# A change to a kernel

A Trainium2 kernel in raw Bass. Each change is traced through the code before it is run; then its result is given, and at the end why.

## The inputs

From the reference program:

~~~python
D_MODEL = 2048
BATCH = 1
SEQ = 256
DEPTH = 2
CHUNK = 64
N_MIXERS = 2
Q_BLOCK = 128
MLA_HEADS = 16
QK_NOPE = 128
QK_ROPE = 64
V_HEAD = 128
Q_LORA = 512
KV_LORA = 512
ROPE_THETA = 10000.0
MLA_QK = QK_NOPE + QK_ROPE
MLA_WIDTH = MLA_HEADS * V_HEAD
MLA_IN = Q_LORA + KV_LORA + QK_ROPE + MLA_WIDTH
ML_HEADS = 8
ML_QK = 128
ML_V = 256
ML_QK_WIDTH = ML_HEADS * ML_QK
ML_WIDTH = ML_HEADS * ML_V
CONV_W = 4
ML_IN = 2 * ML_QK_WIDTH + 2 * ML_WIDTH + 2 * ML_HEADS + ML_WIDTH
ALPHA = (2 * DEPTH) ** 0.25
BETA = (8 * DEPTH) ** -0.25
EPS = 1e-6
DEPTH_2 = 1
HEAD_DIM = 128
N_HEADS_A = D_MODEL // 256
N_KV_A = max(1, N_HEADS_A // 4)
N_HEADS_B = D_MODEL // 256
GRID_W = 64
NA_ROWS = 8
NA_COLS = 16
ROPE_AXIS_DIM = HEAD_DIM // 2
D_FF = -(-(8 * D_MODEL) // (3 * 256)) * 256
NORM_EPS = 1e-6
D_IN = sum(IN_SPLITS)
_drawn_inputs = setup_inputs
def setup_inputs(seed=0):
    out = dict(first_inputs(seed))
    for name, value in second_inputs(seed + 1).items():
        if name != "x":
            out[name + "_2"] = value
    return out
def setup_inputs(seed=0):
    import zlib
    import numpy as np
    out = dict(_drawn_inputs(seed))
    spreads = {}
    factors = {'mla_q_norm': 8.0,
     'mla_kv_norm': 8.0,
     'ml_conv_b': 8.0,
     'ml_head_norm': 8.0,
     'b_ada_2': 3.21,
     'norm1_w_2': 8.0,
     'q_norm_w_2': 8.0,
     'k_norm_w_2': 8.0,
     'nat_rpb_2': 8.0,
     'norm2_w_2': 3.644}
    for name, (base, spread) in spreads.items():
        noise = np.random.default_rng([zlib.crc32(name.encode()), seed]).standard_normal(out[name].shape)
        drawn = base * np.exp(spread * noise) if base else spread * noise
        out[name] = __import__('jax').numpy.asarray(drawn.astype(out[name].dtype))
    for name, factor in factors.items():
        out[name] = (out[name] * factor).astype(out[name].dtype)
    return out
~~~

## The kernel

This version passes the check below. Parts that the changes do not touch are left out, as marked.

~~~python
from contextlib import ExitStack
import concourse.bass as bass
from concourse import mybir
import numpy as np
ALU = mybir.AluOpType
ACT = mybir.ActivationFunctionType
AX_X = mybir.AxisListType.X
F32 = mybir.dt.float32
F32R = mybir.dt.float32r
I32 = mybir.dt.int32
P = 128
SEQ = 256
TOK = SEQ // P
D = 2048
KD = D // P
COLS = 1024
HALF = 512
RING = 4
# ... lines 19 to 26 left out
N_A, N_KV, HD = 8, 2, 128
GRID_W, NA_COLS, REL_R, REL_C = 64, 16, 6, 31
# ... lines 29 to 33 left out
for _name, _n in (("q_norm", 4), ("kv_norm", 4), ("ln_w0", 16), ("ln_b0", 16), ("head_norm", 16), ("conv_w", 64),
                  ("conv_b", 16), ("norm1", 16), ("norm2", 16), ("c", 16)):
# ... lines 36 to 38 left out
for _name, _n in (("ident", 128), ("inv_freq", 32), ("causal", 256), ("window", 64), ("toeplitz", 191),
                  ("cos", 128), ("sin", 128), ("select", 1024)):
# ... lines 41 to 56 left out
B_VB = B_KB + 16
B_MERGE = B_VB + 16
B_WO = B_MERGE + 96
B_FFN = B_WO + 32
B_DOWN = B_FFN + 16 * FFN_PASSES
TURN_PLAN = (
    "c:dve z0:act kr:act krt@0:act z1@1:act cT:split8 krT:act qn0@1:act qn1:act qr:act kn0:dve kn1:act qrT:dve "
    "v0:act v1:act mo0@1:dve mo1:dve "
# ... lines 65 to 71 stand in the diff
LAST_IN_GROUP = {}
FREED = {}
SPLIT_BASE = {}
_total = {"act": 0, "dve": 0, "split": 0, "taps": 0, "product": 0}
_group, _last = 1, {0: None, 1: None}
for _entry in TURN_PLAN:
    _name, _who = _entry.split(":")
    _name, _, _at = _name.partition("@")
# ... lines 80 to 90 left out
for _n, _name in enumerate(("mv0", "mv1", "mo_0", "mo_1", "mz0", "mz1")):
    LAST_BLOCK[_name] = B_VOZ + 16 * (_n + 1)
for _name, _end in (("ga0", 16), ("ga1", 32), ("gb0", 48), ("gb1", 64), ("oa0", 72), ("ob0", 80), ("oa1", 88),
                    ("ob1", 96)):
    LAST_BLOCK[_name] = B_MERGE + _end
for _p in range(FFN_PASSES):
    LAST_BLOCK[f"ffn{_p}"] = B_FFN + 16 * (_p + 1)
BANKS_BEFORE = {_name: 4 * _n for _n, _name in enumerate(
    ("cT", "x1Ta", "x1Tb", "yTa", "yTb", "hTa", "hTb", "mTa", "mTb", "h2Ta", "h2Tb"))}
TURN_COUNT = {}
for _name in GROUP:
    if _name not in LAST_BLOCK and _name not in BANKS_BEFORE:
# ... lines 103 to 114 stand in the diff
    K = 1024
    BASE = 16512
    with ExitStack() as ctx:
        def at(name, kb, shape, dt=F32):
            return nc.alloc_sbuf_tensor_at(name, shape, dt, offset=BASE + int(kb * K))
        def sem(name):
            return ctx.enter_context(nc.semaphore(name))
        raw = at("raw", 0, [P, RING, COLS])
        hi = at("hi", 16, [P, RING, COLS], F32R)
        lo = at("lo", 32, [P, RING, COLS], F32R)
        XH = at("XH", 48, [P, KD, SEQ], F32R)
        XL = at("XL", 64, [P, KD, SEQ], F32R)
        X = at("X", 80, [P, TOK, D])
# ... lines 128 to 162 left out
        qa_tok = at("qa_tok", 128, [P, TOK, N_A, HD])
        yaL = at("yaL", 128, [P, N_A, SEQ], F32R)
        g_row = at("g_row", 136, [P, D])
        qaT = at("qaT", 144, [P, N_A, SEQ])
        yaH = at("yaH", 144, [P, N_A, SEQ], F32R)
        qbT = at("qbT", 152, [P, N_A, SEQ])
        ybH = at("ybH", 152, [P, N_A, SEQ], F32R)
# ... lines 170 to 183 stand in the diff
        xsq = at("xsq", 64, [P, 2 * TOK, COLS])
        g2_row = at("g2_row", 96, [P, D])
        final_row = at("final_row", 56, [P, D])
        tmp = at("tmp", 200, [P, COLS])
        ident = at("ident", 204, [P, P])
# ... lines 189 to 200 left out
        nmax2 = at("nmax2", 206.96875, [P, 32])
        rsum2 = at("rsum2", 207.09375, [P, 32])
        rinv2 = at("rinv2", 207.21875, [P, 32])
# ... lines 204 to 235 left out
        ps = ctx.enter_context(nc.psum_tensor("ps", [P, 8 * HALF], F32))
        w_landed = [sem(f"w_landed{i}") for i in range(RING)]
        hi_ready, lo_ready = sem("hi_ready"), sem("lo_ready")
        block_done = sem("block_done")
        tiles_turned = sem("tiles_turned")
        turn_done = sem("turn_done")
        tile_split = sem("tile_split")
        taps_done = sem("taps_done")
        product_done = sem("product_done")
        freed_sem = {"act": sem("act_freed"), "dve": sem("dve_freed"), "split": tile_split, "taps": taps_done,
                     "product": product_done}
        ada_landed = [sem(f"ada_landed{i}") for i in range(RING)]
        ada_used = sem("ada_used")
        acc_zero = sem("acc_zero")
        bias_landed = [sem(f"bias_landed{i}") for i in range(4)]
        s_dve, s_act = sem("s_dve"), sem("s_act")
        events = {}
        def ev(name):
            if name not in events:
                events[name] = sem("e_" + name)
            return events[name]
# ... lines 257 to 265 stand in the diff
            o = PACK[name][0] + k
            return pk[:, o:o + 1]
        def complete(name):
# ... lines 269 to 273 left out
        def T(name, tok, w=COLS):
            g = grp(name) + tok * 2 * HALF
            return ps[:, g:g + w]
        def landed(n, j):
            two = max(0, min(n + 1, B_DOWN) - B_FFN)
            two = (two + RING - 1 - j) // RING if two > 0 else 0
            return 16 * (n // RING + 1 + two)
# ... lines 281 to 285 left out
        flat = "p a b -> p (a b)"
        block = ctx.enter_context(nc.Block())
        @block.sync
        def _(sp):
            def rows(w, k):
                return w[bass.ds(k * P, P), :] if not isinstance(k, int) else w[k * P:(k + 1) * P, :]
            def stream(n0, nb, source):
# ... lines 293 to 300 left out
                with sp.Fori(first, nb // RING) as g:
                    for j in range(RING):
                        dst, src = source(RING * g + j, j)
                        sp.wait_ge(lo_ready, n0 + RING * g + j - RING + 1)
# ... lines 305 to 369 left out
        def _(pool):
# ... lines 371 to 449 left out
        def _(act):
            own = [0]
            def link(ins):
                own[0] += 1
                ins.then_inc(s_act, 1)
                act.wait_ge(s_act, own[0])
            def hi_block(n, j, count):
                act.wait_ge(w_landed[j], count)
                if not isinstance(n, int) or n >= RING:
                    act.wait_ge(block_done, n - RING + 1)
                nc.scalar.copy(hi[:, j, :], raw[:, j, :]).then_inc(hi_ready, 1)
            def first4(n0):
                for j in range(RING):
                    hi_block(n0 + j, j, landed(n0 + j, j))
# ... lines 464 to 468 left out
            def rest(n0, nb, g0=1):
                c0 = landed(n0, 0)
                with act.Fori(g0, nb // RING) as g:
                    for j in range(RING):
                        hi_block(RING * g + (n0 + j), j, 16 * g + c0)
            def rest_blocks(n0, b0, b1, before=lambda b: None):
                for b in range(b0, b1):
                    before(b)
                    hi_block(n0 + b, b % RING, landed(n0 + b, b % RING))
# ... lines 478 to 482 left out
            def each_tok(name, dst, func=None, scale=1.0, width=COLS, src=lambda ap: ap):
                turn(name)
                for tok in range(TOK):
                    if func is not None:
                        ins = nc.scalar.activation(dst(tok), src(T(name, tok, width)), func)
                    elif scale != 1.0:
                        ins = nc.scalar.mul(dst(tok), src(T(name, tok, width)), scale)
                    else:
                        ins = nc.scalar.copy(dst(tok), src(T(name, tok, width)))
                ins.then_inc(freed_sem["act"], 1)
# ... lines 493 to 511 left out
            def half_squares(q, event, scratch):
                for tok in range(TOK):
                    act.wait_ge(ev(event), 2 * q + tok + 1)
                    nc.scalar.activation(scratch(tok, q), X[:, tok, q * COLS:(q + 1) * COLS], ACT.Square,
                                         accum_out=ss[:, 2 * q + tok:2 * q + tok + 1]).then_inc(ev("x_squares"), 1)
            def rms_tile(n, squares):
                act.wait_ge(ev("x_squares"), squares)
                act.wait_ge(ev("rms"), n)
                nc.scalar.mul(h_norm[:, 1, :], X[:, 1, :], ry[:, 1:2]).then_inc(ev("h_normed"), 1)
            def attention(S, units, pr, prT, nm, rs, keys, H):
                for i in range(units + 6):
# ... lines 523 to 529 stand in the diff
                        nc.scalar.copy(prT[:, u % 2, 0:nk], ps[:, b:b + nk]).then_inc(S["copied"], 1)
                    if i < units:
                        u = i
                        nk = keys(u)
# ... lines 534 to 545 stand in the diff
                if q == 0:
                    first4(B_C)
            act.wait_ge(ev("pack"), 16)
            nc.scalar.activation(c_act[:, :], pk[:, PACK["c"][0]:PACK["c"][0] + 16], ACT.Silu).then_inc(ev("c_act"), 1)
# ... lines 550 to 555 left out
            for i in range(4):
                if i >= 2:
                    act.wait_ge(ev("c_squares"), i - 1)
                nc.scalar.activation(tmp[:, (i % 2) * HALF:(i % 2 + 1) * HALF], ps[:, g + i * HALF:g + (i + 1) * HALF],
                                     ACT.Square, accum_out=ss[:, i:i + 1]).then_inc(ev("c_squares"), 1)
            act.wait_ge(ev("small1"), 16)
            nc.scalar.copy(small_hi[:, :, :], small_raw[:, :, :]).then_inc(ev("small_hi"), 1)
# ... lines 563 to 566 left out
            nc.scalar.copy(krf[:, :], ps[0:ROPE, grp("kr"):grp("kr") + SEQ]).then_inc(freed_sem["act"], 1)
# ... lines 568 to 599 left out
            nc.scalar.activation(X[:, 1, :], X[:, 1, :], ACT.Identity, scale=ry[:, 1:2], bias=shift_col[:, :]) \
              .then_inc(ev("normed"), 1)
            operand_full(("x1Ta", "x1Tb"), "x1_full", lambda k: col("ln_w0", k), lambda k: col("ln_b0", k))
            rest(B_CONV, 16)
            def conv_before(q):
                g = grp(("mlq", "mlk")[q])
                def do(b):
                    for k in range(2 * (b - 4), 2 * (b - 4) + 2) if b < 8 else ():
                        f = 8 * q + k
                        nc.scalar.activation(conv_tmp[:, k, :], ps[:, g + k * SEQ:g + (k + 1) * SEQ], ACT.Identity,
                                             scale=col("conv_w", 3 * 16 + f), bias=col("conv_b", f)) \
                          .then_inc(ev("last_tap"), 1)
                    if 7 <= b < 15:
                        act.wait_ge(taps_done, 8 * q + b - 6)
                        nc.scalar.activation(qkT[:, b - 7, q, :], conv_tmp[:, b - 7, :], ACT.Silu).then_inc(ev("qk"), 1)
# ... lines 615 to 619 left out
            nc.scalar.copy(small_hi[:, :, 0:40], small_raw[:, :, 0:40]).then_inc(ev("small_hi"), 1)
# ... lines 621 to 630 left out
            nc.scalar.activation(ge[:, :], ge[:, :], ACT.Ln, bias=1.0).then_inc(ev("log1p"), 1)
            rest(B_VOZ + 16, 16)
            act.wait_ge(ev("stabiliser"), 1)
            nc.scalar.activation(gF[:, :], gF[:, :], ACT.Exp, scale=-1.0).then_inc(ev("exp_m"), 1)
# ... lines 635 to 642 left out
            def heads_before(b):
                if b >= 6 and (b - 6) % 4 == 0:
                    h = (b - 6) // 4
                    act.wait_ge(M2["arg"], h + 1)
                    nc.scalar.activation(decay[:, h % 2, :], decay[:, h % 2, :], ACT.Exp).then_inc(M2["exp"], 1)
                if b >= 9 and (b - 9) % 4 == 0:
                    h = (b - 9) // 4
                    for tok in range(TOK):
# ... lines 651 to 654 left out
                        nc.scalar.activation(tmp[:, (u % 4) * ML_V:(u % 4 + 1) * ML_V], h_tok[:, h, tok, :], ACT.Square,
                                             accum_out=ss[:, u:u + 1]).then_inc(M2["sq"], 1)
# ... lines 657 to 661 left out
            for name, k0, b0, b1 in (("yTa", 0, 3, 8), ("yTb", 8, 8, 16)):
                for k in range(8):
# ... lines 664 to 666 left out
                    nc.scalar.mul(XH[:, k0 + k, :], ps[:, o:o + SEQ], col("head_norm", k0 + k)).then_inc(M2["hi"], 1)
# ... lines 668 to 672 left out
            nc.scalar.copy(toep_r[:, :], toep[:, :]).then_inc(ev("toep_r"), 1)
            act.wait_ge(ev("rel"), 64)
            nc.scalar.copy(rel_parts[:, :, :], rel[:, :, :]).then_inc(ev("rel_hi"), 1)
# ... lines 676 to 700 left out
            whole("qb", qbT[:, :, :].rearrange(flat), HD_SCALE)
            rest(B_KB, 16)
            first4(B_VB)
            whole("kb", kbT[:, :, :].rearrange(flat))
            rest(B_VB, 16)
            first3(B_MERGE)
            each_tok("vb", lambda t: vb_tok[:, t, :])
# ... lines 708 to 722 stand in the diff
            first4(B_WO)
            for name in ("mTa", "mTb"):
                g = grp(name)
                for k in range(4):
                    k0 = (8 if name == "mTb" else 0) + 2 * k
                    bank_turned(name, k)
                    nc.scalar.copy(XH[:, k0:k0 + 2, :].rearrange(flat), ps[:, g + k * HALF:g + (k + 1) * HALF]) \
# ... lines 730 to 751 left out
            def ffn_out(p, parity):
# ... lines 753 to 759 left out
                nc.scalar.copy(dst, tmp[:, :].rearrange("p (k t) -> p k t", k=4)).then_inc(ev("ffn_hi"), 1)
# ... lines 761 to 783 left out
        def _(dve):
# ... lines 785 to 791 left out
            def link(ins):
                after(mark(ins))
            def lo_block(n, j):
                dve.wait_ge(hi_ready, n + 1)
                nc.vector.tensor_tensor(lo[:, j, :], raw[:, j, :], hi[:, j, :].bitcast(F32), ALU.subtract) \
                  .then_inc(lo_ready, 1)
            def ada_block(u, k):
# ... lines 799 to 805 left out
                nc.vector.scalar_tensor_tensor(out=acc, in0=ada_raw[:, m % RING, :], scalar=c_act[:, k:k + 1], in1=acc,
                                               op0=ALU.mult, op1=ALU.add).then_inc(ada_used, 1)
            def first4(n0):
                for j in range(RING):
                    lo_block(n0 + j, j)
# ... lines 811 to 813 left out
            def rest(n0, nb, name=None, hooks=(), g0=1):
                if name not in ADA_BESIDE and not hooks:
                    with dve.Fori(g0, nb // RING) as g:
                        for j in range(RING):
                            lo_block(RING * g + (n0 + j), j)
                    return
                rest_blocks(n0, RING, nb, nb, name, hooks)
            def rest_blocks(n0, b0, b1, nb, name=None, hooks=(), before=lambda b: None, beside=None):
                name, start = beside or (name, 0)
                nb -= start
                count = ADA_BESIDE.get(name, 0)
                for b in range(b0, b1):
                    before(b)
                    lo_block(n0 + b, b % RING)
                    done = b - start - RING
                    for m in range(count * done // (nb - RING), count * (done + 1) // (nb - RING)):
                        ada_block((ADA_FIRST[name] + m) // KD, (ADA_FIRST[name] + m) % KD)
                    if done < len(hooks):
                        hooks[done]()
# ... lines 833 to 882 left out
            def split_operand(first, event):
                for k in range(0, KD, 2):
                    src = tmp[:, (k % 4) * SEQ:(k % 4 + 2) * SEQ]
                    h, l = (m[:, k:k + 2, :].rearrange(flat) for m in (XH, XL))
                    dve.wait_ge(ev(event), k // 2 + 1)
                    link(nc.vector.tensor_copy(h, src))
                    nc.vector.tensor_tensor(l, src, h.bitcast(F32), ALU.subtract).then_inc(tile_split, 1)
            def attention(S, units, nm, rs, ri, yt, keys, prepare, gate, H, L):
                inverse = {}
                for i in range(units + 6):
# ... lines 893 to 899 stand in the diff
                          .then_inc(S["maxed"], 1)
                    if 1 <= i <= units:
                        u = i - 1
                        dve.wait_ge(S["exped"], u + 1)
                        mark(nc.vector.reciprocal(ri[:, u:u + 1], rs[:, u:u + 1]))
# ... lines 905 to 911 stand in the diff
                            dve.wait_ge(S["backed"], (u - 4) // 2 + 1)
                        if gate is None:
                            ins = nc.vector.tensor_scalar(yt[:, u % 4, :], ps[:, b:b + P], ri[:, u:u + 1], None,
                                                          ALU.mult)
                        else:
                            ins = nc.vector.scalar_tensor_tensor(out=yt[:, u % 4, :], in0=ps[:, b:b + P],
                                                                 scalar=ri[:, u:u + 1], in1=gate(u), op0=ALU.mult,
                                                                 op1=ALU.mult)
                        ins.then_inc(S["scaled"], 1)
# ... lines 921 to 927 stand in the diff
            nc.vector.memset(ones[:, :], 1.0).then_inc(ev("ones"), 1)
            for q in range(4):
                dve.wait_ge(ev("x_hi"), q + 1)
                nc.vector.tensor_tensor(XL[:, 4 * q:4 * q + 4, :], xT_raw[:, 4 * q:4 * q + 4, :],
                                        XH[:, 4 * q:4 * q + 4, :].bitcast(F32), ALU.subtract).then_inc(ev("x_lo"), 1)
# ... lines 933 to 972 left out
            nc.vector.tensor_tensor(small_lo[:, :, :], small_raw[:, :, :], small_hi[:, :, :].bitcast(F32),
                                    ALU.subtract).then_inc(ev("small_lo"), 1)
# ... lines 975 to 1031 left out
            nc.vector.tensor_scalar(X[:, 0, :], X[:, 0, :], mvar[:, 0, 0:1], ry[:, 0:1], ALU.subtract, ALU.mult) \
              .then_inc(ev("normed"), 1)
            lo_block(B_CONV + 3, 3)
            split_operand("x1Ta", "x1_full")
            def x1_rows(i):
                def do():
                    tok = i // 2
                    if i == 0:
                        dve.wait_ge(ev("rows0"), 32)
                        dve.wait_ge(*complete("x1Tb"))
                    if i % 2:
                        dve.wait_ge(ev("x1_rows"), i)
                    nc.vector.tensor_tensor(X[:, tok, :], X[:, tok, :], (row_b if i % 2 else row_w)[:, :],
                                            ALU.add if i % 2 else ALU.mult).then_inc(ev("x1_rows"), 1)
# ... lines 1046 to 1048 left out
            def conv_before(q):
                g = grp(("mlq", "mlk")[q])
                def do(b):
                    if not 5 <= b < 13:
                        return
                    k = b - 5
                    f = 8 * q + k
                    dve.wait_ge(ev("last_tap"), 8 * q + (k | 1) + 1)
                    for s in range(1, TAPS):
                        ins = nc.vector.scalar_tensor_tensor(
                            out=conv_tmp[:, k, s:], in0=ps[:, g + k * SEQ:g + (k + 1) * SEQ - s],
                            scalar=col("conv_w", (TAPS - 1 - s) * 16 + f), in1=conv_tmp[:, k, s:],
                            op0=ALU.mult, op1=ALU.add)
                        ins.then_inc(taps_done, 1) if s == TAPS - 1 else link(ins)
# ... lines 1063 to 1067 left out
            nc.vector.tensor_tensor(small_lo[:, :, 0:40], small_raw[:, :, 0:40], small_hi[:, :, 0:40].bitcast(F32),
                                    ALU.subtract).then_inc(ev("small_lo"), 1)
# ... lines 1070 to 1090 left out
            nc.vector.tensor_tensor(gF[:, :], gF[:, :], gM[:, :], ALU.add).then_inc(ev("stabiliser"), 1)
# ... lines 1092 to 1105 left out
            def decay_argument(h):
# ... lines 1107 to 1121 left out
                nc.vector.scalar_tensor_tensor(out=decay[:, h % 2, SEQ:SEQ + P], in0=ps[:, b + P:b + SEQ],
                                               scalar=G_col[:, 1, h:h + 1], in1=causal[:, 0:P], op0=ALU.add,
                                               op1=ALU.add).then_inc(M2["arg"], 1)
# ... lines 1125 to 1172 left out
            def split_y(name, k0):
                for k in range(8):
                    dve.wait_ge(M2["hi"], k0 + (k | 1) + 1)
# ... lines 1176 to 1200 left out
            nc.vector.tensor_tensor(rel_parts[64:, :, :], rel[64:, :, :], rel_parts[64:, :, :].bitcast(F32),
                                    ALU.subtract).then_inc(ev("rel_parts"), 1)
# ... lines 1203 to 1241 left out
            def rope_heads(x, heads, tok, event):
# ... lines 1243 to 1255 left out
                def sums():
                    mark(nc.vector.tensor_tensor(x0, t[0], t[1], ALU.subtract))
                    nc.vector.tensor_tensor(x1, t[2], t[3], ALU.add).then_inc(ev(event), 1)
# ... lines 1259 to 1261 left out
            def wait_tables():
                dve.wait_ge(ev("tables2"), 64)
                dve.wait_ge(freed_sem["act"], FREED["qa"][1])
            def wait_kva():
                dve.wait_ge(freed_sem["act"], FREED["kva"][1])
# ... lines 1267 to 1277 left out
            def add_window(c0, c1):
                def do():
                    if c0 == 0:
                        dve.wait_ge(ev("window"), 16)
                        dve.wait_ge(freed_sem["act"], FREED["biasb"][1])
                    v = na_bias[:, c0:c1].rearrange("p c h i -> p c (h i)")
                    mark(nc.vector.tensor_tensor(
                        v, v, window[:, c0:c1].unsqueeze(2).broadcast_to([P, c1 - c0, N_A * REL_R]), ALU.add))
                return do
            rest(B_VB, 16, "vb", steps[22:] + [add_window(16 * i, 16 * i + 16) for i in range(4)])
# ... lines 1288 to 1308 stand in the diff
                for tok in range(TOK):
                    if tok == 0:
# ... lines 1311 to 1318 stand in the diff
                first3(n0) if n == 3 else first4(n0)
                turn(name)
                q = n // 2
# ... lines 1322 to 1328 stand in the diff
                free(ins)
                if n == 1:
                    merge_columns(name, q, first_tok)
                if n < 3:
                    rest(n0, 8, ("ob0", "oa1", "ob1")[n])
            for name in ("mTa", "mTb"):
# ... lines 1335 to 1345 left out
            def gated_residual(name, q, row, event):
                turn(name)
                for tok in range(TOK):
# ... lines 1349 to 1355 left out
                    nc.vector.tensor_tensor(xs, xs, tmp[:, :], ALU.add).then_inc(ev(event), 1)
# ... lines 1357 to 1377 left out
            def ffn_out(p, parity):
# ... lines 1379 to 1384 left out
                nc.vector.tensor_tensor(FL[sl], tmp[:, :].rearrange("p (k t) -> p k t", k=4), FH[sl].bitcast(F32),
                                        ALU.subtract).then_inc(ev("ffn_lo"), 1)
# ... lines 1387 to 1418 left out
        def _(pe):
            mm = nc.tensor.matmul
# ... lines 1421 to 1427 left out
            def token_major(name, n0, nb, H, L, need=None, width=COLS, per_block=1, blocks=None,
                            then=lambda b: None):
                b0, b1 = blocks or (0, nb)
                g = start(name) if b0 == 0 else grp(name)
                for b in range(b0, b1):
                    j = b % RING
                    pe.wait_ge(lo_ready, n0 + b + 1)
                    for sub in range(per_block):
                        k = b * per_block + sub
                        if need is not None:
                            pe.wait_ge(*need(k))
                        for tok in range(TOK):
                            xh, xl = (m[:, k, tok * P:(tok + 1) * P] for m in (H, L))
                            for x, w, first in ((xh, hi, k == 0), (xh, lo, False), (xl, hi, False)):
                                for c in range(COLS // per_block // HALF):
                                    o = g + (2 * tok + c) * HALF
                                    c0 = (sub + c) * HALF
                                    ins = mm(ps[:, o:o + HALF], x, w[:, j, c0:c0 + HALF], start=first,
                                             stop=(k == nb * per_block - 1 and x is xl), skip_group_check=True)
                    ins.then_inc(block_done, 1)
                    then(b)
# ... lines 1449 to 1455 left out
            def feature_major(name, n0, nb, H, L, need=None, per=1):
                g = start(name)
                for j in range(RING):
                    pe.wait_ge(lo_ready, n0 + j + 1)
# ... lines 1460 to 1463 left out
                if nb > RING:
                    with pe.Fori(1, nb // RING) as gg:
                        for j in range(RING):
                            pe.wait_ge(lo_ready, RING * gg + (n0 + j + 1))
# ... lines 1468 to 1480 left out
            def transposes(name, tiles, waits={}):
                g = start(name)
                for n, (o, src) in enumerate(tiles):
                    if n in waits:
                        pe.wait_ge(*waits[n])
                    ins = nc.tensor.transpose(ps[0:src.shape[1], g + o:g + o + P], src, ident[:, :])
                    if name in BANKS_BEFORE and n % 4 == 3:
                        ins.then_inc(tiles_turned, 1)
                if name not in BANKS_BEFORE:
                    done(ins)
            def operand_tiles(src, k0):
                return [(k * SEQ + tok * P, src[:, tok, (k0 + k) * P:(k0 + k + 1) * P])
                        for k in range(8) for tok in range(TOK)]
            def attention(S, units, pr, prT, yt, keys, operands, values):
                for i in range(units + 6):
# ... lines 1496 to 1502 stand in the diff
                        for n, (q, kk) in enumerate(ops):
                            ins = mm(ps[:, b:b + nk], q, kk, start=(n == 0), stop=(n == len(ops) - 1),
                                     skip_group_check=True)
# ... lines 1506 to 1512 stand in the diff
                        for t in range(keys(u) // P):
                            ins = nc.tensor.transpose(ps[:, b + t * P:b + (t + 1) * P], pr[:, u % 3, t * P:(t + 1) * P],
                                                      ident[:, :])
# ... lines 1516 to 1522 stand in the diff
                        n = keys(u) // P
                        for t in range(n):
                            ins = mm(ps[:, b:b + P], prT[:, u % 2, t * P:(t + 1) * P], values(u, t), start=(t == 0),
                                     stop=(t == n - 1), skip_group_check=True)
                        ins.then_inc(S["summed"], 1)
                    if i >= 6 and i % 2 == 0:
                        h = (i - 6) // 2
                        pe.wait_ge(S["scaled"], 2 * h + 2)
# ... lines 1531 to 1537 stand in the diff
            token_major("c", B_C, 16, XH, XL, lambda k: (ev("x_lo"), k // 4 + 1))
            token_major("z0", B_Z, 16, XH, XL)
            small_linear("kr", ROPE, 1)
            g = start("krt")
            pe.wait_ge(ev("ident"), 16)
# ... lines 1543 to 1563 left out
            def mla_operands(u):
                h, blk = u // 2, u % 2
                r0 = (h % 2) * ROPE
                t, nk = slice(blk * P, (blk + 1) * P), P * (1 + blk)
# ... lines 1568 to 1572 left out
            pe.wait_ge(ev("normed"), 2)
# ... lines 1574 to 1581 left out
            def ada_columns(name, units):
                g = start(name)
                pe.wait_ge(ada_used, 16 * units)
                for vec in range(2):
                    for k in range(KD):
                        o = g + 16 * vec + k
                        ins = mm(ps[:, o:o + 1], acc_s[:, vec, k * P:(k + 1) * P], ones[:, 0:1], start=True, stop=True,
                                 skip_group_check=True)
# ... lines 1590 to 1600 left out
            def head_scores(h):
# ... lines 1602 to 1604 left out
                mm(ps[:, b:b + SEQ], select[:, h, :], ge[:, :], start=True, stop=True,
                   skip_group_check=True).then_inc(M2["bc"], 1)
# ... lines 1607 to 1611 left out
                mm(ps[:, b + SEQ:b + SEQ + P], kk[:, P:SEQ], qq[:, P:SEQ], start=True, stop=True,
                   skip_group_check=True).then_inc(M2["st"], 1)
# ... lines 1614 to 1654 left out
            for name, kc0, kc1 in (("biasa", 0, 40), ("biasb", 40, GRID_W)):
                g = start(name)
                for kc in range(kc0, kc1):
                    o = g + (kc - kc0) // 10 * HALF + (kc - kc0) % 10 * N_A * REL_R
                    c0 = GRID_W - 1 - kc
# ... lines 1660 to 1666 left out
            token_major("qa", B_QA, 16, XH, XL, lambda k: (tile_split, SPLIT_BASE["hTa"] + k // 2 + 1))
            token_major("kva", B_KVA, 8, XH, XL, per_block=2)
            feature_major("qb", B_QB, 16, XH, XL)
            feature_major("kb", B_KB, 16, XH, XL)
            token_major("vb", B_VB, 16, XH, XL)
            pe.wait_ge(ev("qk_roped"), 4)
            ada_row("g1", 12)
# ... lines 1674 to 1700 stand in the diff
            ada_columns("ada2", 20)
            pe.wait_ge(ev("h_normed"), 4)
            transposes("h2Ta", operand_tiles(h_norm, 0))
            transposes("h2Tb", operand_tiles(h_norm, 8))
            def ffn_pass(p, parity, freed=None, tiles=None):
                g = ((GROUP["ffn0"] + parity) % 2) * 4 * HALF
                if freed is None:
# ... lines 1708 to 1750 left out
    tok = np.arange(SEQ)
# ... lines 1752 to 1792 left out
~~~

## The check

Each version is built for the chip and then run in the instruction-level simulator with its race detector on. The run must end, and the outputs must be finite and agree with the reference within bounds. A version can fail by a data race, a semaphore race, a deadlock, NaN or inf, wrong values, a read of memory that it has not written, or a refusal by the build. The simulator fills memory that was never written with NaN and refuses most reads of bytes that still belong to an earlier tile.

## Change 1, to the kernel above

~~~diff
--- before.py
+++ after.py
@@ -65,7 +65,7 @@
     "x1Ta@1:split4 x1Tb:split4 mlq:taps8 mlk:taps8 mv0:act gates:dve mv1:act mo_0:act mo_1:act mz0:act mz1@0:act "
     "yTa:split8 lo0:dve yTb:split8 lo1@1:dve "
     "biasa:act biasb:act ada1:dve hTa@1:split4 hTb:split4 qa:act kva:act qb:act kb:act vb:act g1:act qaT:act kaT:act "
-    "ga0@0:act ga1:act gb0:act gb1:act oa0:dve ob0:dve oa1:dve ob1:dve mTa:split4 wo0:dve mTb:split4 wo1@0:dve "
+    "ga0@0:act ga1@0:act gb0@0:act gb1:act oa0:dve ob0:dve oa1:dve ob1:dve mTa:split4 wo0:dve mTb:split4 wo1@0:dve "
     "g2:act ada2:dve h2Ta:split4 h2Tb:split4").split() \
     + [f"ffn{i}:product1" for i in range(FFN_PASSES)] + ["down0:dve", "down1:dve"]
 GROUP = {}
@@ -103,12 +103,19 @@
         TURN_COUNT[_name] = len(TURN_COUNT) + 1
 ADA_BESIDE = {"z0": 16, "z1": 16, "mo0": 16, "mo1": 16, "mlq": 14, "mlk": 14, "mv0": 16, "mv1": 16, "mo_0": 20,
               "mo_1": 20, "mz0": 6, "mz1": 6, "lo0": 16,
-              "qa": 16, "kb": 8, "vb": 16, "ga0": 22, "ga1": 22, "gb0": 22, "gb1": 22, "oa0": 6, "ob0": 6, "oa1": 6,
-              "ob1": 6, "wo0": 20, "wo1": 20}
+              "qa": 18, "kva": 4, "kb": 8, "vb": 16, "ga0": 12, "ga1": 22, "gb0": 22, "gb1": 22, "oa0": 6, "ob0": 6,
+              "oa1": 6, "ob1": 6, "wo0": 22, "wo1": 22}
 ADA_FIRST = {}
 for _name, _n in ADA_BESIDE.items():
     ADA_FIRST[_name] = sum(ADA_BESIDE[_m] for _m in ADA_FIRST)
 N_UNITS = sum(ADA_BESIDE.values()) // KD
+STEPS_AFTER = {}
+_step = 0
+for _block in range(31):
+    _n = 2 if _block in (3, 6, 9, 12, 15) else 1
+    STEPS_AFTER[_block] = tuple(range(_step, _step + _n))
+    _step += _n
+assert _step == 36
 def two_block_kernel(nc, positions, x, xT, pack, const, gate_b, qk_norm, rpbT, mla_w_in, mla_w_qb, mla_w_kvb,
                      mla_w_out, ml_w_in, ml_w_out, ln_w, ln_b, w_ada, b_ada, w_in, w_oa, w_ob, w_out, w_gate, w_up,
                      w_down, final_w, out):
@@ -170,14 +177,13 @@
         kbT = at("kbT", 160, [P, N_A, SEQ])
         ybL = at("ybL", 160, [P, N_A, SEQ], F32R)
         vb_tok = at("vb_tok", 168, [P, TOK, N_A * HD])
-        sig_a = at("sig_a", 168, [P, TOK, D])
-        sig_b = at("sig_b", 184, [P, TOK, D])
+        sig_a = at("sig_a", 168, [P, 2, TOK, COLS])
+        sig_b = at("sig_b", 184, [P, 2, TOK, COLS])
         kva_tok = at("kva_tok", 176, [P, TOK, 4, HD])
         kaT = at("kaT", 180, [P, N_KV, SEQ])
         na_bias = at("na_bias", 182, [P, GRID_W, N_A, REL_R])
         prob2 = at("prob2", 194, [P, 3, SEQ])
         probT2 = at("probT2", 197, [P, 2, SEQ])
-        y_tok2 = at("y_tok2", 199, [P, 4, P])
         merged = sig_a
         FH = at("FH", 112, [P, KF, SEQ], F32R)
         FL = at("FL", 156, [P, KF, SEQ], F32R)
@@ -257,9 +263,18 @@
         def att_sems(tag):
             return {n: sem(f"{tag}_{n}") for n in ("scored", "maxed", "exped", "turned", "copied", "summed", "scaled",
                                                    "backed", "hi", "lo")}
-        A1, A3 = att_sems("mla"), att_sems("blk")
-        def bank(S, n):
-            return ((n + 4) % 8 if S is A1 else n) * HALF
+        A1 = att_sems("mla")
+        A3 = {n: sem(f"blk_{n}") for n in ("scored", "maxed", "exped", "normed", "turned", "copied", "summed", "hi",
+                                           "lo")}
+        def bank(n):
+            return (n + 4) % 8 * HALF
+        def score_slot(u):
+            return 4 * HALF + (u % 4) * SEQ
+        turn_slot = 6 * HALF
+        def value_slot(h):
+            return 7 * HALF + (h % 2) * SEQ
+        def blk_head(h):
+            return (ybH, ybL, h) if h < N_A else (yaH, yaL, h - N_A)
         M2 = {n: sem(f"ml_{n}") for n in ("prep", "prepc", "st", "bc", "arg", "exp", "w", "pv", "h", "sq", "y",
                                           "hi")}
         def col(name, k):
@@ -523,7 +538,7 @@
                     if 2 <= i < units + 2:
                         u = i - 2
                         nk = keys(u)
-                        b = bank(S, 3 + u % 2)
+                        b = bank(3 + u % 2)
                         act.wait_ge(S["turned"], u + 1)
                         if u >= 2:
                             act.wait_ge(S["summed"], u - 1)
@@ -534,12 +549,12 @@
                         act.wait_ge(S["maxed"], u + 1)
                         if u >= 3:
                             act.wait_ge(S["turned"], u - 2)
-                        nc.scalar.activation(pr[:, u % 3, 0:nk], ps[:, bank(S, u % 3):bank(S, u % 3) + nk], ACT.Exp,
+                        nc.scalar.activation(pr[:, u % 3, 0:nk], ps[:, bank(u % 3):bank(u % 3) + nk], ACT.Exp,
                                              bias=nm[:, u:u + 1], accum_out=rs[:, u:u + 1]).then_inc(S["exped"], 1)
                     if i >= 6 and i % 2 == 0:
                         h = (i - 6) // 2
                         act.wait_ge(S["backed"], h + 1)
-                        nc.scalar.copy(H(h), ps[:, bank(S, 7):bank(S, 7) + SEQ]).then_inc(S["hi"], 1)
+                        nc.scalar.copy(H(h), ps[:, bank(7):bank(7) + SEQ]).then_inc(S["hi"], 1)
             for q in range(4):
                 act.wait_ge(ev(f"xT{q}"), 16)
                 nc.scalar.copy(XH[:, 4 * q:4 * q + 4, :], xT_raw[:, 4 * q:4 * q + 4, :]).then_inc(ev("x_hi"), 1)
@@ -708,15 +723,43 @@
             whole("g1", g_row[:, :])
             whole("qaT", qaT[:, :, :].rearrange(flat), HD_SCALE)
             whole("kaT", kaT[:, :, :].rearrange(flat), width=2 * SEQ)
-            attention(A3, 32, prob2, probT2, nmax2, rsum2, lambda u: SEQ,
-                      lambda h: yaH[:, h, :] if h < N_A else ybH[:, h - N_A, :])
+            def blk_step(i):
+                if i < 32:
+                    act.wait_ge(A3["maxed"], i + 1)
+                    if i >= 3:
+                        act.wait_ge(A3["turned"], i - 2)
+                    o = score_slot(i)
+                    nc.scalar.activation(prob2[:, i % 3, :], ps[:, o:o + SEQ], ACT.Exp, bias=nmax2[:, i:i + 1],
+                                         accum_out=rsum2[:, i:i + 1]).then_inc(A3["exped"], 1)
+                if i >= 3 and i % 2 and i < 34:
+                    h = (i - 3) // 2
+                    act.wait_ge(A3["turned"], 2 * h + 2)
+                    if h:
+                        act.wait_ge(A3["summed"], h)
+                    nc.scalar.copy(probT2[:, :, :].rearrange(flat), ps[:, turn_slot:turn_slot + HALF]) \
+                      .then_inc(A3["copied"], 1)
+                if i >= 4 and i % 2 == 0:
+                    h = (i - 4) // 2
+                    H, _, hh = blk_head(h)
+                    act.wait_ge(A3["summed"], h + 1)
+                    nc.scalar.copy(H[:, hh, :], ps[:, value_slot(h):value_slot(h) + SEQ]).then_inc(A3["hi"], 1)
+            def gate(name, sig, q):
+                each_tok(name, lambda t: sig[:, q, t, :], ACT.Sigmoid)
             fourth(B_MERGE)
-            rest(B_MERGE, 16)
-            for n, (name, sig) in enumerate((("ga0", sig_a), ("ga1", sig_a), ("gb0", sig_b), ("gb1", sig_b))):
-                first4(B_MERGE + 16 * (n + 1))
-                c0 = n % 2 * COLS
-                each_tok(name, lambda t: sig[:, t, c0:c0 + COLS], ACT.Sigmoid)
-                rest(B_MERGE + 16 * (n + 1), 16 if n < 3 else 8)
+            for b in range(4, 48):
+                if b == 19:
+                    act.wait_ge(A3["summed"], N_A)
+                    gate("ga0", sig_a, 0)
+                if b == 35:
+                    act.wait_ge(A3["summed"], 2 * N_A)
+                    gate("ga1", sig_a, 1)
+                for i in STEPS_AFTER.get(b - 4, ()):
+                    blk_step(i)
+                hi_block(B_MERGE + b, b % RING, landed(B_MERGE + b, b % RING))
+            for n, (name, q) in enumerate((("gb0", 0), ("gb1", 1))):
+                first4(B_MERGE + 16 * (n + 3))
+                gate(name, sig_b, q)
+                rest(B_MERGE + 16 * (n + 3), 16 if n < 1 else 8)
             for n in range(3):
                 first4(B_MERGE + 72 + 8 * n)
                 rest(B_MERGE + 72 + 8 * n, 8)
@@ -893,7 +936,7 @@
                     if i < units:
                         u = i
                         nk = keys(u)
-                        b = bank(S, u % 3)
+                        b = bank(u % 3)
                         dve.wait_ge(S["scored"], u + 1)
                         prepare(u, b, nk)
                         nc.vector.tensor_reduce(nm[:, u:u + 1], ps[:, b:b + nk], AX_X, ALU.max, negate=True) \
@@ -905,7 +948,7 @@
                         inverse[u] = own[0]
                     if 4 <= i < units + 4:
                         u = i - 4
-                        b = bank(S, 5 + u % 2)
+                        b = bank(5 + u % 2)
                         after(inverse[u])
                         dve.wait_ge(S["summed"], u + 1)
                         if u >= 4:
@@ -921,7 +964,7 @@
                     if i >= 7 and i % 2 == 1:
                         h = (i - 7) // 2
                         dve.wait_ge(S["hi"], h + 1)
-                        nc.vector.tensor_tensor(L(h), ps[:, bank(S, 7):bank(S, 7) + SEQ], H(h).bitcast(F32),
+                        nc.vector.tensor_tensor(L(h), ps[:, bank(7):bank(7) + SEQ], H(h).bitcast(F32),
                                                 ALU.subtract) \
                           .then_inc(S["lo"], 1)
             skip = lambda: None
@@ -1288,21 +1331,45 @@
             first3(B_MERGE)
             after(own[0])
             dve.wait_ge(ev("qk_roped"), 4)
-            def add_bias(u, b, nk):
-                if u >= 16:
-                    h, blk = (u - 16) // 2, u % 2
+            def add_bias(u, b):
+                if u < 16:
+                    h, blk = u // 2, u % 2
                     i0 = 2 - 2 * blk
                     v = ps[:, b:b + SEQ].rearrange("p (r c) -> p r c", r=4)
                     link(nc.vector.tensor_tensor(v, v, na_bias[:, :, h, i0:i0 + 4].rearrange("p c r -> p r c"),
                                                  ALU.add))
-            attention(A3, 32, nmax2, rsum2, rinv2, y_tok2, lambda u: SEQ, add_bias, None,
-                      lambda h: yaH[:, h, :] if h < N_A else ybH[:, h - N_A, :],
-                      lambda h: yaL[:, h, :] if h < N_A else ybL[:, h - N_A, :])
+            def blk_step(i):
+                if i < 32:
+                    o = score_slot(i)
+                    dve.wait_ge(A3["scored"], i + 1)
+                    add_bias(i, o)
+                    nc.vector.tensor_reduce(nmax2[:, i:i + 1], ps[:, o:o + SEQ], AX_X, ALU.max, negate=True) \
+                      .then_inc(A3["maxed"], 1)
+                if 1 <= i <= 32:
+                    u = i - 1
+                    dve.wait_ge(A3["exped"], u + 1)
+                    link(nc.vector.reciprocal(rinv2[:, u:u + 1], rsum2[:, u:u + 1]))
+                    nc.vector.tensor_scalar(prob2[:, u % 3, :], prob2[:, u % 3, :], rinv2[:, u:u + 1], None,
+                                            ALU.mult).then_inc(A3["normed"], 1)
+                if i >= 5 and i % 2:
+                    h = (i - 5) // 2
+                    H, L, hh = blk_head(h)
+                    dve.wait_ge(A3["hi"], h + 1)
+                    nc.vector.tensor_tensor(L[:, hh, :], ps[:, value_slot(h):value_slot(h) + SEQ],
+                                            H[:, hh, :].bitcast(F32), ALU.subtract).then_inc(A3["lo"], 1)
+            def blk_before(off):
+                def do(b):
+                    for i in STEPS_AFTER.get(off + b - 4, ()):
+                        blk_step(i)
+                return do
             lo_block(B_MERGE + 3, 3)
-            rest(B_MERGE, 16, "ga0")
+            rest_blocks(B_MERGE, 4, 16, 16, "ga0", before=blk_before(0))
             for n, name in enumerate(("ga1", "gb0", "gb1")):
-                first4(B_MERGE + 16 * (n + 1))
-                rest(B_MERGE + 16 * (n + 1), 16, name)
+                n0, before = B_MERGE + 16 * (n + 1), blk_before(16 * (n + 1))
+                for b in range(RING):
+                    before(b)
+                    lo_block(n0 + b, b)
+                rest_blocks(n0, 4, 16, 16, name, before=before)
             first4(B_MERGE + 64)
             rest(B_MERGE + 64, 8, "oa0")
             def merge_columns(name, q, first_tok):
@@ -1311,8 +1378,8 @@
                         after(first_tok)
                     else:
                         dve.wait_ge(freed_sem["dve"], FREED[name][1])
-                    m = merged[:, tok, q * COLS:(q + 1) * COLS]
-                    nc.vector.tensor_tensor(m, m, sig_b[:, tok, q * COLS:(q + 1) * COLS], ALU.add) \
+                    m = merged[:, q, tok, :]
+                    nc.vector.tensor_tensor(m, m, sig_b[:, q, tok, :], ALU.add) \
                       .then_inc(ev("merged"), 1)
             for n, name in enumerate(("oa0", "ob0", "oa1", "ob1")):
                 n0 = B_MERGE + 72 + 8 * n
@@ -1322,7 +1389,7 @@
                 sig = (sig_a, sig_b)[n % 2]
                 dve.wait_ge(freed_sem["act"], FREED[("ga", "gb")[n % 2] + str(q)][1])
                 for tok in range(TOK):
-                    v = sig[:, tok, q * COLS:(q + 1) * COLS]
+                    v = sig[:, q, tok, :]
                     ins = nc.vector.tensor_tensor(v, v, T(name, tok), ALU.mult)
                     if tok == 0:
                         first_tok = mark(ins)
@@ -1496,7 +1563,7 @@
                     if i < units:
                         u = i
                         nk = keys(u)
-                        b = bank(S, u % 3)
+                        b = bank(u % 3)
                         if u >= 3:
                             pe.wait_ge(S["exped"], u - 2)
                         ops = operands(u)
@@ -1506,7 +1573,7 @@
                         ins.then_inc(S["scored"], 1)
                     if 2 <= i < units + 2:
                         u = i - 2
-                        b = bank(S, 3 + u % 2)
+                        b = bank(3 + u % 2)
                         pe.wait_ge(S["exped"], u + 1)
                         if u >= 2:
                             pe.wait_ge(S["copied"], u - 1)
@@ -1516,7 +1583,7 @@
                         ins.then_inc(S["turned"], 1)
                     if 3 <= i < units + 3:
                         u = i - 3
-                        b = bank(S, 5 + u % 2)
+                        b = bank(5 + u % 2)
                         pe.wait_ge(S["copied"], u + 1)
                         if u >= 2:
                             pe.wait_ge(S["scaled"], u - 1)
@@ -1531,7 +1598,7 @@
                         if h >= 1:
                             pe.wait_ge(S["lo"], h)
                         for tok in range(TOK):
-                            ins = nc.tensor.transpose(ps[:, bank(S, 7) + tok * P:bank(S, 7) + (tok + 1) * P],
+                            ins = nc.tensor.transpose(ps[:, bank(7) + tok * P:bank(7) + (tok + 1) * P],
                                                       yt[:, (2 * h + tok) % 4, :], ident[:, :])
                         ins.then_inc(S["backed"], 1)
             pe.wait_ge(ev("ones"), 1)
@@ -1674,27 +1741,52 @@
             transposes("qaT", [(h * SEQ + tok * P, qa_tok[:, tok, h, :]) for h in range(N_A) for tok in range(TOK)])
             transposes("kaT", [(h * SEQ + tok * P, kva_tok[:, tok, h, :]) for h in range(N_KV) for tok in range(TOK)])
             pe.wait_ge(freed_sem["act"], FREED["kaT"][1])
-            def blk_operands(u):
-                h, blk = (u % 16) // 2, u % 2
-                t = slice(blk * P, (blk + 1) * P)
-                if u < 16:
-                    return [(qaT[:, h, t], kaT[:, h // (N_A // N_KV), :])]
-                return [(qbT[:, h, t], kbT[:, h, :])]
-            def blk_values(u, t):
-                h = (u % 16) // 2
-                return kva_tok[:, t, N_KV + h // (N_A // N_KV), :] if u < 16 else vb_tok[:, t, h * HD:(h + 1) * HD]
-            attention(A3, 32, prob2, probT2, y_tok2, lambda u: SEQ, blk_operands, blk_values)
+            def blk_step(i):
+                if i < 32:
+                    h, t = (i % 16) // 2, slice(i % 2 * P, (i % 2 + 1) * P)
+                    q, k = (qbT[:, h, t], kbT[:, h, :]) if i < 16 else (qaT[:, h, t], kaT[:, h // (N_A // N_KV), :])
+                    if i >= 4:
+                        pe.wait_ge(A3["exped"], i - 3)
+                    o = score_slot(i)
+                    mm(ps[:, o:o + SEQ], q, k, start=True, stop=True, skip_group_check=True).then_inc(A3["scored"], 1)
+                if i >= 4 and i % 2 == 0:
+                    h = (i - 4) // 2
+                    pe.wait_ge(A3["copied"], h + 1)
+                    if h >= 2:
+                        pe.wait_ge(A3["lo"], h - 1)
+                    o = value_slot(h)
+                    for t in range(TOK):
+                        v = vb_tok[:, t, h * HD:(h + 1) * HD] if h < N_A \
+                            else kva_tok[:, t, N_KV + (h - N_A) // (N_A // N_KV), :]
+                        ins = mm(ps[:, o:o + SEQ], v, probT2[:, t, :], start=(t == 0), stop=(t == TOK - 1),
+                                 skip_group_check=True)
+                    ins.then_inc(A3["summed"], 1)
+                if 2 <= i < 34:
+                    u = i - 2
+                    pe.wait_ge(A3["normed"], u + 1)
+                    if u >= 2 and u % 2 == 0:
+                        pe.wait_ge(A3["copied"], u // 2)
+                    for t in range(TOK):
+                        o = turn_slot + t * SEQ + u % 2 * P
+                        ins = nc.tensor.transpose(ps[:, o:o + P], prob2[:, u % 3, t * P:(t + 1) * P], ident[:, :])
+                    ins.then_inc(A3["turned"], 1)
+            def blk_after(off):
+                def do(b):
+                    for i in STEPS_AFTER.get(off + b, ()):
+                        blk_step(i)
+                return do
+            for n, name in enumerate(("ga0", "ga1", "gb0")):
+                token_major(name, B_MERGE + 16 * n, 16, XH, XL, then=blk_after(16 * n))
             pe.wait_ge(A3["lo"], 16)
-            for n, name in enumerate(("ga0", "ga1", "gb0", "gb1")):
-                token_major(name, B_MERGE + 16 * n, 16, XH, XL)
+            token_major("gb1", B_MERGE + 48, 16, XH, XL)
             for n, name in enumerate(("oa0", "ob0", "oa1", "ob1")):
                 token_major(name, B_MERGE + 64 + 8 * n, 8, *((yaH, yaL) if n % 2 == 0 else (ybH, ybL)))
             pe.wait_ge(ev("merged"), 2)
-            transposes("mTa", operand_tiles(merged, 0))
+            transposes("mTa", operand_tiles(merged[:, 0], 0))
             m_tiles = lambda k: (tile_split, SPLIT_BASE["mTa"] + k // 2 + 1)
             token_major("wo0", B_WO, 16, XH, XL, m_tiles, blocks=(0, 5))
             pe.wait_ge(ev("merged"), 4)
-            transposes("mTb", operand_tiles(merged, 8))
+            transposes("mTb", operand_tiles(merged[:, 1], 0))
             token_major("wo0", B_WO, 16, XH, XL, m_tiles, blocks=(5, 16))
             token_major("wo1", B_WO + 16, 16, XH, XL)
             ada_row("g2", 24)
~~~

### Trace

**Step 1. The diff.**
- TURN_PLAN: ga1 and gb0 pinned to PSUM group 0 (banks 0-3). gb1 falls to group 1.
- ADA_BESIDE rebalanced with a new "kva" entry. STEPS_AFTER spreads 36 steps over 31 blocks.
- sig_a and sig_b become [P,2,TOK,COLS]. y_tok2 is removed.
- A3 gets "normed" and loses "scaled" and "backed". New slots: scores in banks 4-5 (four of 256 columns), turns in bank 6, values in bank 7 (two of 256 columns).
- ACT, DVE and PE: `attention(A3, ...)` is replaced by `blk_step`, interleaved with the weight blocks. The b heads come first.
- Merge indexing and transposes follow the new sig layout.

**Step 2. Counts.** Through lo0 the ADA sum is 192. The old tail is 40+88+24+40=192 and the new one 18+4+8+16+12+66+24+44=192, so N_UNITS stays 24. The DVE call for block B_KVA is left out, so whether it passes "kva" cannot be read. For STEPS_AFTER, blocks 0-15 hold steps 0-20, block 16 holds 21 and block 30 holds 35. The total is 36 and the assertion holds.

**Step 3. Groups and deadlock.** Can ga1 start in group 0? PE finishes block 15, runs steps 19 and 20, then needs ga0 freed. ACT at b=19 waits `summed` 8, which PE step 18 (after block 14) gives. That step needs `copied` 8 from ACT step 17 and `normed` 17 from DVE step 17, both issued before ACT's b=19. PE step 20 needs `copied` 9 from ACT step 19, which follows the gate; the gate needs only ga0's blocks, already done.
At b=35 ACT waits `summed` 16, given by PE step 34 after block 29; ACT's own steps end at b=34.
In general PE step i needs DVE step i-1 and ACT step i-1, DVE step i needs ACT step i-1 and PE step i, and ACT step i needs PE step i and the first half of DVE step i. No cycle appears. A group is reached on ACT and DVE after block B+3, whose hi needs only block B done.

**Step 4. SBUF reuse.** sig_a q=0 covers 168-176, the bytes of vb_tok. Its readers are heads 0-7, closed by `act.wait_ge(A3["summed"], N_A)`. sig_a q=1 covers 176-184: kva_tok, kaT and the start of na_bias, closed by `summed` 16. sig_b 184-200 is written later still, past prob2 and probT2. ybH[h] overlays qbT[h]: scores read it at steps 2h and 2h+1, and ACT writes it at step 2h+4 after `summed`. ybL over kbT and yaH over qaT match head for head. yaL takes 128-136, whose qa_tok was read by the qaT transposes, and PE waited on kaT freed.

**Step 5. prob2 and probT2.** ACT rewrites prob2[u%3] after `turned` u-2, which counts unit u-3. DVE normalises after `exped` and PE transposes after `normed`. probT2 for head h waits `summed` h. The value product takes v [keys, HD] as stationary and probT2[:, t, :] [keys, 256] as moving, giving [HD, 256], the layout that ybH needs. Bytes and shapes are right.

**Step 6. Bank 6.** Units 2h and 2h+1 fill it, ACT copies after `turned` 2h+2, and PE for the next even unit waits `copied` u//2. Exclusive use of the whole bank holds here.

**Step 7. Banks 4 and 5.** `4 * HALF + (u % 4) * SEQ` puts units 0 and 1 both in bank 4. PE step 0 writes columns 0-255 of the bank and increments `scored` to 1. DVE step 0 then runs add_bias, reading and writing those columns, and the reduce. What holds PE step 1, which writes columns 256-511 of bank 4? For i=1 the test `if i >= 4` is false, and block 1 waits only for lo_ready, whose lo_block on DVE comes before DVE step 0. So nothing orders PE's score 1 with DVE's accesses for unit 0.
A middle trip: PE step 9 writes unit 9 (slot 1, bank 4) after `exped` 6. Step 8 had waited `normed` 7. Unit 8 sits in slot 0 of bank 4, and DVE's `scored` 9 work and ACT's Exp on it remain open. Likewise ACT's Exp of unit 8 and DVE's add_bias of unit 9 touch bank 4 with no wait between them: DVE step 9 begins after `scored` 10, having seen only `exped` 8, while Exp of unit 8 gives 9.

**Step 8. Does disjointness by column suffice?** The Trainium skill on PSUM states that two engines in the same bank and quadrant at once collide even at disjoint columns, reads against reads included, and that guarding must be by bank and quadrant. All partitions are used here, so the quadrants coincide. The surrounding code keeps that discipline: `dve.wait_ge(ev("last_tap"), 8 * q + (k | 1) + 1)` and `M2["hi"], k0 + (k | 1) + 1` wait for both halves of a bank, and the replaced attention gave each unit its own bank.

**Step 9. Bank 7.** Head 1's values go to columns 256-511 at PE step 6, after `copied` 2. ACT's hi copy of head 0 (step 4) precedes copied 2 (step 5), so that pair is ordered. DVE's lo read of head 0 is in DVE step 5. PE step 6 makes no `lo` wait since h=1 fails `h >= 2`, and PE step 5 waited on DVE only for `normed` 4, from DVE step 4. This is a second unordered pair in one bank.

**Step 10. Tail.** gb1 in group 1 waits `lo` 16, which follows every attention reader. merged[:, q, tok, :] matches `operand_tiles(merged[:, 0], 0)`.

**Step 11. Weighing.** Byte ordering, reuse and progress close. What remains is bank sharing without order: first PE score 1 against DVE on unit 0 in bank 4, repeated for every pair, and then bank 7. The interleaved weight blocks can separate some pairs in time but order none of them. The forecast is a race reported as a PSUM bank conflict. The doubt is whether the detector works by bank or only by bytes; under the latter the kernel would likely pass.

Verdict before the run: it fails with a data race (chance of passing: 38 in 100).

### Result

The version failed with a data race.

~~~text
PsumBankConflict: PSUM bank conflict (core 0): DVE READ(ps) and the earlier PE WRITE(ps) both use PSUM bank 4, partitions 0-31, and nothing orders them: the earlier instruction is PE instruction #5658 and engine DVE is only synchronized with PE instructions through #5645.
Prior Instruction I-15500 :  PE Matmult out=[dt.float32@ps_set+2304:[[4096, 128], [1, 256]]] in=[dt.float32@kbT_97_set:[[2048, 128], [1, 256]], dt.float32@qbT_95_set+128:[[2048, 128], [1, 128]]] start_tensor_calc=True stop_tensor_calc=True tile_size=(128, 128) tile_position=(0, 0)  update:S[blk_scored]++1
Current Instruction I-8235 : DVE TensorTensor wait:S[blk_scored]>=1 out=[dt.float32@ps_set+2048:[[4096, 128], [1, 256]]] in=[dt.float32@ps_set+2048:[[4096, 128], [1, 256]], dt.float32@na_bias_104_set+2:[[3072, 128], [1, 4], [48, 64]]] op=AluOpType.add  update:S[s_dve]++1
~~~

## Trying a fix

Step 7 found this: `ps_set+2304` is unit 1's score, written by PE, and `ps_set+2048` is unit 0's, under DVE's `add_bias` after `blk_scored`>=1; both lie in bank 4. Step 9's `lo` pair in bank 7 is the same slip and is mended too.

~~~diff
--- before.py
+++ after.py
@@ -270,5 +270,5 @@
             return (n + 4) % 8 * HALF
         def score_slot(u):
-            return 4 * HALF + (u % 4) * SEQ
+            return (4 + u % 2) * HALF
         turn_slot = 6 * HALF
         def value_slot(h):
@@ -1746,6 +1746,6 @@
                     h, t = (i % 16) // 2, slice(i % 2 * P, (i % 2 + 1) * P)
                     q, k = (qbT[:, h, t], kbT[:, h, :]) if i < 16 else (qaT[:, h, t], kaT[:, h // (N_A // N_KV), :])
-                    if i >= 4:
-                        pe.wait_ge(A3["exped"], i - 3)
+                    if i >= 2:
+                        pe.wait_ge(A3["exped"], i - 1)
                     o = score_slot(i)
                     mm(ps[:, o:o + SEQ], q, k, start=True, stop=True, skip_group_check=True).then_inc(A3["scored"], 1)
@@ -1753,6 +1753,6 @@
                     h = (i - 4) // 2
                     pe.wait_ge(A3["copied"], h + 1)
-                    if h >= 2:
-                        pe.wait_ge(A3["lo"], h - 1)
+                    if h >= 1:
+                        pe.wait_ge(A3["lo"], h)
                     o = value_slot(h)
                     for t in range(TOK):
~~~

Adjacent units now use different banks, and a score enters its bank only after the Exp of unit `i - 2`, which follows DVE's work there. Head `h` enters bank 7 after `lo` reaches `h`. Both waits rest on DVE step `i - 1` or earlier, and PE step `i` already needs that step's `normed`, so no cycle appears. The left-out `kva` call and buffer reuse by the rebalanced counts remain the main risk. Chance of passing: 85 in 100.

The patched version passed the check.

The run confirms the patched version as a whole; it was not run on a chip. The patch cures the fault, giving up two of the four score slots and the overlap of head `h+1`'s values with `lo` of head `h`. The bank 7 hunk was not tested alone. That PE step `i` already needs the `normed` of DVE step `i - 1` is false of step 34, which makes no `normed` wait; its `lo` 15 needs only DVE step 33, so there is still no cycle.

## Why change 1 failed

The rule that decides the case comes from the Trainium skill on PSUM, and the check applies it: two engines must not be in one bank and quadrant at once, whatever the columns. Before the change, `bank(S, u % 3)` gave neighbouring units different banks, and the `exped` wait from `u >= 3` held PE until the bank's previous unit had passed DVE and ACT.

A chip would be harmed whenever the accesses overlap in time: the skill reports a `PSUM_COLLISION` error, wrong data on colliding reads and mostly dropped ScalarE or VectorE writes. How often they would overlap was not run.

The trace in hindsight. The forecast was right. Step 7 decided it, and step 8 supplied the bank rule.

One slip in step 3: "whose hi needs only block B done". `act.wait_ge(block_done, n - RING + 1)` with n = B+3 asks for a count of B, which means blocks through B-1. The absence of a cycle is unaffected.

Step 7 also errs where it says that ACT's Exp of unit 8 and DVE's add_bias of unit 9 have no wait between them. ACT runs step 8 before `hi_block` for b = 10. DVE's `lo_block` for b = 10 waits for that block's `hi_ready`, and DVE step 9 comes only after it. Step 11's remark that the weight blocks order none of the pairs holds for the pairs that step names, PE's odd score against DVE's work on the even unit and the pair in bank 7, but not for this ACT and DVE pair.

Step 2 left open whether the unprinted DVE call for `B_KVA` passes "kva". The first result settles step 11's doubt: the detector works by bank.

Step 9's pair in bank 7 is real by the code, but no run reported it. The patched version closes it with `pe.wait_ge(A3["lo"], h)` from h = 1; the two column slots of `value_slot` stay and do no harm.

To carry over. When a change packs several units into one PSUM bank, check that every access by one engine is ordered against other engines' accesses to the whole bank and quadrant, including the first trips that an `if i >= n` leaves without a wait.
